# A change to a kernel

A Trainium2 kernel in raw Bass. Each change is traced through the code before it is run; then its result is given, and at the end why.

## The inputs

From the reference program:

~~~python
D_MODEL = 1024
BATCH = 1
SEQ = 1024
DEPTH = 1
DEC_BATCH = 8
DEC_SEQ = 1
PAST_LEN = 1024
PAGE_SIZE = 128
CHUNK = 128
A_GROUPS = 8
A_GROUP_DIM = 64
A_WIDTH = A_GROUPS * A_GROUP_DIM
HEAD_DIM = 64
HEADS_PER_GROUP = 4
DILATION_GROUPS = ((128, 1), (512, 4), (2048, 16))
N_DGROUPS = len(DILATION_GROUPS)
B_QK_WIDTH = N_DGROUPS * HEADS_PER_GROUP * HEAD_DIM
B_OUT_WIDTH = HEADS_PER_GROUP * HEAD_DIM
ROPE_THETA = 10000.0
IN_SPLITS = (A_WIDTH, 2 * A_WIDTH, 2 * A_WIDTH + B_QK_WIDTH, 2 * A_WIDTH + 2 * B_QK_WIDTH,
             2 * A_WIDTH + 3 * B_QK_WIDTH, 2 * A_WIDTH + 3 * B_QK_WIDTH + D_MODEL)
IN_WIDTH = 2 * A_WIDTH + 3 * B_QK_WIDTH + 2 * D_MODEL
N_EXPERT_GROUPS = 4
EXPERTS_PER_GROUP = 8
N_EXPERTS = N_EXPERT_GROUPS * EXPERTS_PER_GROUP
TOP_K = 2
D_EXPERT = 512
MOE_BLOCK = 128
EPS = 1e-6
kernel_name = 'gated_gmlp_dilated_swa_hiermoe_step'
~~~

The reference program's inputs, by name, type and shape:

~~~text
x_prompt: float32 [1, 1024, 1024]
x_sample: float32 [8, 1, 1024]
cache_kv_g0: float32 [1, 8, 128, 2, 4, 64]
cache_kv_g1: float32 [1, 8, 512, 2, 4, 64]
cache_kv_g2: float32 [1, 8, 1024, 2, 4, 64]
norm1_g: float32 [1, 1024]
w_in: float32 [1, 1024, 5376]
b_in: float32 [1, 5376]
a_ln_g: float32 [1, 512]
a_ln_b: float32 [1, 512]
w_spatial: float32 [1, 8, 128, 128]
b_spatial: float32 [1, 8, 128]
w_a_proj: float32 [1, 512, 1024]
w_b_proj: float32 [1, 256, 1024]
w_o: float32 [1, 1024, 1024]
norm2_g: float32 [1, 1024]
w_group_router: float32 [1, 1024, 4]
b_group_router: float32 [1, 4]
w_expert_router: float32 [1, 1024, 32]
b_expert_router: float32 [1, 32]
w_gate: float32 [1, 32, 1024, 512]
w_up: float32 [1, 32, 1024, 512]
w_down: float32 [1, 32, 512, 1024]
final_norm_g: float32 [1024]
~~~

## The kernel

This version passes the check below. Parts that the changes do not touch are left out, as marked.

~~~python
from contextlib import ExitStack, contextmanager
import numpy as np
import concourse.bass as bass
from concourse import mybir
from concourse.alu_op_type import AluOpType as ALU
ACT = mybir.ActivationFunctionType
F32 = mybir.dt.float32
F32R = mybir.dt.float32r
I32 = mybir.dt.int32
X = mybir.AxisListType.X
P = 128
D = 1024
KD = D // P
SEQ = 1024
NS = 8
TOK = SEQ + NS
NT = SEQ // P
TILES = NT + 1
# ... lines 19 to 25 left out
H = 4
DH = 64
HW = H * DH
SCALE = DH ** -0.5
# ... lines 30 to 36 left out
NBMAX = NE + 2 * TOK // BLK
NONE = 1 << 12
assert NONE > 2 * TOK
CW = 256
AR = HW + 2 * H
COL_U, COL_VA, COL_Q, COL_K, COL_V = 0, AW, 2 * AW, 2 * AW + NG * HW, 2 * AW + 2 * NG * HW
COL_GA = 2 * AW + 3 * NG * HW
COL_GB = COL_GA + D
ZW = COL_GB + D
CHUNKS = []
for _g in range(NG):
    CHUNKS += [("v", _g, COL_V + _g * HW), ("q", _g, COL_Q + _g * HW), ("k", _g, COL_K + _g * HW)]
# ... lines 49 to 56 left out
NTC = TOK // TC
STEPS = []
for _c in range(NC1):
    if CHUNKS[_c][0] == "u":
        STEPS += [(_c, n, j) for n in range(2) for j in range(NTC)]
    elif CHUNKS[_c][0] in "qk":
        STEPS += [(_c, n, j) for j in range(3) for n in range(2)]
    else:
        STEPS += [(_c, t, 0) for t in range(TILES)]
NSTEP = len(STEPS)
TJ = ((0, 352), (352, 704), (704, TOK))
FIRST_STEP = [min(i for i, s in enumerate(STEPS) if s[0] == c) for c in range(NC1)]
# ... lines 69 to 73 left out
def rows(t):
    return P if t < NT else NS
def has_prev(g, j):
    return (g == 0 and j > 0) or (g == 1 and j % 2 == 1)
def token_cols(t):
    return slice(t * P, t * P + rows(t))
def gather_rows(ap, g):
    if g == 0:
        return ap.rearrange("(j p) c -> p j c", p=P)
    if g == 1:
        return ap.rearrange("(f p r) c -> p r f c", p=P, r=4)
    return ap.rearrange("(p r) c -> p r c", r=NT)
def perm_rows(ap, g, t):
    if g == 0:
        return ap[t * P:(t + 1) * P]
    if g == 1:
        return ap.rearrange("(i r) c -> r i c", r=4)[t // 2, (t % 2) * P:(t % 2 + 1) * P]
    return ap.rearrange("(i r) c -> r i c", r=NT)[t]
def keeps(g, t):
    return t < NT and t * P >= SEQ - KEEP[g]
def kept_rows(ap, g, t):
    first = t * P - (SEQ - KEEP[g])
    return ap[first:first + P]
KEPT_COLS = [[7], [2 * n + 1 for n in range(4)], list(range(NT))]
TURNS = []
for _g in range(NG):
# ... lines 100 to 106 stand in the diff
    return ap.rearrange("(i r) c -> r i c", r=4 if g == 1 else NT)[KEPT_COLS[g].index(n)]
def build(nc, a, out):
    ctx = ExitStack()
    with ctx:
        front = []
        def sem(name):
            front.append(nc.alloc_semaphore(name))
            return front[-1]
        def sem_b(name):
            return ctx.enter_context(nc.semaphore(name))
        def scratch(name, shape, dt=F32):
            return nc.dram_tensor(name, shape, dt, kind="Internal").ap()
        att_d = scratch("att_records", (NG, TOK, AR))
        v_d = scratch("v_rows", (NG, SEQ, HW))
        new_d = scratch("sample_qkv", (NG * 3, NS, HW))
        stat_d = scratch("sample_stats", (NG, 2, NS * H))
        gl_d = scratch("gate_logits", (2 * (NCH - NC1), P, TOK))
        x2_d = scratch("x_after_mix", (TOK, D))
        h2_d = scratch("moe_input", (TOK, D))
        ys_d = scratch("expert_rows", (2 * TOK, D))
        base = (nc.sbuf_base + 63) // 64 * 64
        top = nc.sbuf_usable_end
        class Region:
            def __init__(self, at, end=top):
                self.at, self.end = at, end
            def __call__(self, name, shape, dt=F32):
                size = int(np.prod(shape[1:])) * 4
                t = nc.alloc_sbuf_tensor_at(name, shape, dt, offset=self.at)
                self.at += (size + 31) // 32 * 32
                assert self.at <= self.end, (name, self.at, self.end)
                return t
        keep = Region(base)
        ident = keep("ident", [P, P])
# ... lines 140 to 148 left out
        hh_at = keep.at
        r0 = Region(hh_at)
        hh = r0("h_T_hi", [P, KD, TOK], F32R)
        hl = r0("h_T_lo", [P, KD, TOK], F32R)
        raw_at = r0.at
# ... lines 154 to 156 left out
        r1_at = r0.at
        psum = ctx.enter_context(nc.psum_tensor("psum", [P, 8, 512], F32))
        def bank(i):
            return psum[:, i, :]
# ... lines 161 to 177 left out
        u_at = r1.at
        uT = r1("u_T", [P, 4, TOK])
        r1b_at = r1.at
        qT = r1("q_T", [P, 2, TOK])
        kT = r1("k_T", [P, 2, TOK])
        vg = r1("v_group", [P, NT, HW])
        vn = r1("v_natural", [P, 4, HW])
        brow = r1("bias_row", [P, 2, CW])
        cs = Region(r1.at, r1.at + 12288)("cos_sin", [P, TILES, 2, 2 * DH])
        cosT, sinT = uT[:, 2], uT[:, 3]
# ... lines 188 to 193 left out
        zf = r1("z_features", [P, 3, 352])
        zs = r1("z_halves_swapped", [P, 3, 352])
        rot = r1("kept_key_rows", [P, 3, HW])
        qks = r1("sample_q_k", [NS, 2, HW])
        vsm = r1("sample_v", [NS, HW])
# ... lines 199 to 211 left out
        s_sq = sem("squares_summed")
        s_hn = sem("h_normed")
        s_hT = sem("h_transposed")
        s_hh = sem("h_hi_ready")
        s_hl = sem("h_lo_ready")
        s_w = [sem(f"w_chunk_in{i}") for i in range(2)]
        s_b = [sem(f"bias_chunk_in{i}") for i in range(2)]
        s_cs = sem("cos_sin_in")
# ... lines 220 to 223 left out
        s_fm = sem("feature_rows_ready")
        s_rp = sem("rotation_terms")
        s_zs = [sem(f"halves_swapped{i}") for i in range(3)]
        s_csT = sem("cos_sin_transposed")
        s_cst = sem("cos_sin_T_ready")
        s_rT = sem("keys_turned_back")
        s_kr = sem("key_rows_ready")
        s_qs = sem("sample_q_k_stored")
        s_vs = sem("sample_v_stored")
        s_qk = sem("qk_T_ready")
        s_ro = [sem(f"key_rows_stored{i}") for i in range(3)]
# ... lines 235 to 252 left out
        QK = [i for i, s in enumerate(STEPS) if CHUNKS[s[0]][0] in "qk"]
        QPOS = {s: n for n, s in enumerate(QK)}
        ADDED = [0]
        for i in QK:
            ADDED.append(ADDED[-1] + (2 if STEPS[i][2] == 2 else 1))
        EVICT_DVE = [i for i, s in enumerate(STEPS) if CHUNKS[s[0]][0][0] == "v"]
        DPOS = {s: n for n, s in enumerate(EVICT_DVE)}
        FPOS = {s: n for n, s in enumerate(i for i in range(NSTEP) if i not in DPOS)}
        def bias_loads(c):
            return sum(CHUNKS[n][0][0] == "v" for n in range(c % 2, c + 1, 2))
        def wait_evicted(eng, i):
            if i in DPOS:
                eng.wait_ge(s_z, DPOS[i] + 1)
            else:
                eng.wait_ge(s_fm, FPOS[i] + 1)
# ... lines 268 to 270 left out
            return n // 4 + 1
        with nc.Block() as block:
            @block.sync
            def _(sp):
                def load_x(t):
                    if t >= 3:
                        sp.wait_ge(s_hT, t - 2)
                    sp.dma_start(xin[0:rows(t), t % 3, :], x_rows[t]).then_inc(s_x[t % 3], 16)
                def load_chunk(c):
                    kind, _, col = CHUNKS[c]
                    if c >= 2:
                        sp.wait_ge(s_wl, c - 1)
                    sp.dma_start(raw[:, c % 2], w_in_v[:, :, col:col + CW]).then_inc(s_w[c % 2], 16)
                    if c < NC1 and kind[0] == "v":
                        if bias_loads(c) > 1:
                            old = max(n for n in range(c % 2, c, 2) if CHUNKS[n][0][0] == "v")
                            sp.wait_ge(s_z, DPOS[FIRST_STEP[old + 1] - 1] + 1)
                        sp.dma_start(brow[:, c % 2, :], a["b_in"][0, col:col + CW].partition_broadcast(P)) \
                          .then_inc(s_b[c % 2], 16)
                load_x(0)
                sp.dma_start(g1row[:], a["norm1_g"][0].partition_broadcast(P)).then_inc(s_const, 16)
                sp.dma_start(ident[:], a["c_ident"]).then_inc(s_const, 16)
                sp.dma_start(brows[:], a["b_in"][0].rearrange("(j p) -> j p", p=P)).then_inc(s_const, 16)
                load_x(1)
                sp.dma_start(raw[:, 0], w_in_v[:, :, CHUNKS[0][2]:CHUNKS[0][2] + CW]).then_inc(s_w[0], 16)
                load_x(2)
# ... lines 297 to 307 stand in the diff
                    c, t, _ = STEPS[i]
                    kind, g, _ = CHUNKS[c]
                    if kind == "v":
                        sp.wait_ge(s_z, DPOS[i] + 1)
                        if t == NT:
                            sp.dma_start(new_d[3 * g + 2], vsm[:]).then_inc(s_vs, 16)
                            sp.dma_start(kv_s[g][:, 1], vsm[:]).then_inc(s_vs, 16)
                        else:
                            sp.dma_start(v_d[g, t * P:(t + 1) * P], vn[:, t % 4, :]).then_inc(s_vo[t % 4], 16)
                            if keeps(g, t):
                                sp.dma_start(kept_rows(kv_p[g][:, 1], g, t), vn[:, t % 4, :]) \
                                    .then_inc(s_vo[t % 4], 16)
                def store_turned(n):
                    _, g, t = TURNS[n]
                    sp.wait_ge(s_kr, n + 1)
                    if t is None:
                        for which in range(2):
                            sp.dma_start(new_d[3 * g + which], qks[:, which, :]).then_inc(s_qs, 16)
                        sp.dma_start(kv_s[g][:, 0], qks[:, 1, :]).then_inc(s_qs, 16)
                    else:
                        m = KEPT_POS[n]
                        sp.dma_start(turned_rows(kv_p[g][:, 0], g, t), rot[:, m % 3, :]).then_inc(s_ro[m % 3], 16)
                def load_values(g):
                    for t in range(NT - 4, NT):
                        sp.wait_ge(s_vo[t % 4], 16 * v_stored(NT * g + t))
                    if g:
                        sp.wait_ge(s_pv, NT * g)
                    dst = vg[:].rearrange("p (r f) c -> p r f c", f=2) if g == 1 else vg[:]
                    sp.dma_start(dst, gather_rows(v_d[g], g)).then_inc(s_vg, 16)
                def store_record(n):
                    g, j = ATT[n]
                    sp.wait_ge(s_rec, n + 1)
                    sp.dma_start(perm_rows(att_d[g, 0:SEQ], g, j), rec[:, n % 4, :]) \
                      .then_inc(s_recd[n % 4], 16)
# ... lines 342 to 351 stand in the diff
                        if CHUNKS[c2][0] == "k" and i - 2 == FIRST_STEP[c2]:
                            load_values(CHUNKS[c2][1])
                    if i - 2 in TURN_AT:
                        store_turned(TURN_AT[i - 2])
                    if i - 4 in AT_STEP:
                        store_record(AT_STEP[i - 4])
                load_chunk(NC1 + 1)
                for s in range(3):
                    sp.wait_ge(s_ro[s], 16 * len(range(s, len(KEPT_POS), 3)))
                sp.wait_ge(s_qs, 48 * NG)
                sp.wait_ge(s_vs, 32 * NG)
                for s in range(4):
                    sp.wait_ge(s_recd[s], 16 * rec_stored(max(n for n in range(len(ATT)) if n % 4 == s)))
            @block.scalar
            def _(act):
                def h_hi(t):
                    r = rows(t)
                    act.wait_ge(s_hT, t + 1)
                    for half in range(2):
                        src = bank(3 + 2 * (t % 2) + half).rearrange("p (k q) -> p k q", k=4)[:, :, 0:r]
                        nc.scalar.copy(hh[:, 4 * half:4 * half + 4, t * P:t * P + r], src).then_inc(s_hh, 1)
                def norm_root(t):
                    r = rows(t)
                    act.wait_ge(s_x[t % 3], 16 * (t // 3 + 1))
                    if t:
                        act.wait_ge(s_sq, 2 * t)
                    nc.scalar.activation(junk[0:r, :], xin[0:r, t % 3, :], ACT.Square,
                                         accum_out=ss[0:r, t:t + 1]).then_inc(s_sq, 1)
                    act.wait_ge(s_sq, 2 * t + 1)
                    nc.scalar.activation(ss[0:r, t:t + 1], ss[0:r, t:t + 1], ACT.Sqrt, scale=1.0 / D,
                                         bias=eps[0:r, :]).then_inc(s_sq, 1)
# ... lines 383 to 387 left out
                nc.scalar.copy(bcol[:], bank(0)[:, 0:ZW // P]).then_inc(s_bcol, 1)
# ... lines 389 to 398 left out
                norm_root(2)
                h_hi(1)
                for i in range(NSTEP + 3):
                    if i + 3 < TILES:
                        norm_root(i + 3)
                    if i + 2 < TILES:
                        h_hi(i + 2)
                    if i < NSTEP and i == SPLIT_AT[STEPS[i][0]]:
                        split_hi(STEPS[i][0] + 1)
                    if i < NSTEP and CHUNKS[STEPS[i][0]][0] == "u":
                        c, n, j = STEPS[i]
                        f = 2 * CHUNKS[c][1] + n
                        act.wait_ge(s_pj, i + 1)
                        act.wait_ge(s_qk, ADDED[-1] if f >= 2 else ADDED[-3])
                        nc.scalar.activation(uT[:, f, j * TC:(j + 1) * TC], bank(i % 2)[:, 0:TC],
                                             ACT.Gelu_apprx_tanh,
                                             bias=bcol[:, COL_U // P + f:COL_U // P + f + 1]).then_inc(s_fm, 1)
                    if i in QPOS:
                        c, n, j = STEPS[i]
                        m = QPOS[i]
                        w = TJ[j][1] - TJ[j][0]
                        f = CHUNKS[c][2] // P + n
                        act.wait_ge(s_pj, i + 1)
                        if m == 0:
                            act.wait_ge(s_bcol, 1)
                        if m >= 3:
# ... lines 425 to 453 stand in the diff
                        nc.scalar.copy(probT[:, 0:H, :].rearrange("p a q -> p (a q)"), bank(5)).then_inc(s_pTa, 1)
                    if i in AT_STEP:
                        b = AT_STEP[i]
                        g, j = ATT[b]
                        k0 = 0 if has_prev(g, j) else P
                        act.wait_ge(s_nm, b + 1)
                        for h in range(H):
                            e = nc.scalar.activation(prob[:, h, k0:2 * P], prob[:, h, k0:2 * P], ACT.Exp,
                                                     bias=rec[:, b % 4, HW + h:HW + h + 1],
                                                     accum_out=rec[:, b % 4, HW + H + h:HW + H + h + 1])
                        e.then_inc(s_ex, 1)
                    if i >= 1 and i - 1 < NSTEP and CHUNKS[STEPS[i - 1][0]][0] == "va":
                        c, t, _ = STEPS[i - 1]
                        half = va[0:rows(t), t, CHUNKS[c][1] * CW:(CHUNKS[c][1] + 1) * CW]
                        act.wait_ge(s_z, DPOS[i - 1] + 1)
                        nc.scalar.activation(half, half, ACT.Gelu_apprx_tanh).then_inc(s_gelu, 1)
            @block.vector
            def _(dve):
                link = chain_of(dve, s_dve)
                nc.vector.memset(eps[:], EPS).then_inc(s_eps, 1)
                nc.vector.memset(logits[:, NT, :], 0.0).then_inc(s_eps, 1)
                dve.wait_ge(s_const, 16 * 3)
                def split_lo(c):
                    dve.wait_ge(s_wh, c + 1)
                    nc.vector.tensor_tensor(wl[:, c % 2].rearrange("p k n -> p (k n)"),
                                            raw[:, c % 2].rearrange("p k n -> p (k n)"),
                                            wh[:, c % 2].rearrange("p k n -> p (k n)").bitcast(F32),
                                            ALU.subtract).then_inc(s_wl, 1)
                def h_lo(t):
                    r = rows(t)
                    for half in range(2):
                        dve.wait_ge(s_hh, 2 * t + half + 1)
                        src = bank(3 + 2 * (t % 2) + half).rearrange("p (k q) -> p k q", k=4)[:, :, 0:r]
                        cols = slice(t * P, t * P + r)
                        ks = slice(4 * half, 4 * half + 4)
                        nc.vector.tensor_tensor(hl[:, ks, cols], src, hh[:, ks, cols].bitcast(F32),
                                                ALU.subtract).then_inc(s_hl, 1)
                def norm_rows(t):
                    r = rows(t)
                    xr = xin[0:r, t % 3, :]
                    dve.wait_ge(s_x[t % 3], 16 * (t // 3 + 1))
                    dve.wait_ge(s_sq, 2 * (t + 1))
                    rs = rstd[0:r, t:t + 1]
                    link(nc.vector.reciprocal(rs, ss[0:r, t:t + 1]))
                    nc.vector.scalar_tensor_tensor(xr, xr, rs, g1row[0:r, :], ALU.mult, ALU.mult).then_inc(s_hn, 1)
                dve.wait_ge(s_warm, 1)
                norm_rows(0)
                norm_rows(1)
                h_lo(0)
                split_lo(0)
# ... lines 504 to 509 stand in the diff
                        split_lo(STEPS[i][0] + 1)
                    if i in DPOS:
                        c, t, _ = STEPS[i]
                        kind, g, _ = CHUNKS[c]
                        r = rows(t)
                        dve.wait_ge(s_pj, i + 1)
                        dve.wait_ge(s_b[c % 2], 16 * bias_loads(c))
                        if kind == "va":
                            dst = va[0:r, t, g * CW:(g + 1) * CW]
                        elif t < NT:
                            if NT * g + t >= 4:
                                dve.wait_ge(s_vo[t % 4], 16 * v_stored(NT * g + t - 4))
                            dst = vn[:, t % 4, :]
                        else:
                            if g:
                                dve.wait_ge(s_vs, 32 * g)
                            dst = vsm[:]
                        nc.vector.tensor_tensor(dst, bank(i % 2)[0:r, 0:CW], brow[0:r, c % 2, :],
                                                ALU.add).then_inc(s_z, 1)
                    if i + 2 < TILES:
                        h_lo(i + 2)
                    if i - 1 in QPOS:
                        c, n, j = STEPS[i - 1]
                        kind, g, _ = CHUNKS[c]
                        m = QPOS[i - 1]
                        t0, t1 = TJ[j]
                        z, y = zf[:, m % 3, 0:t1 - t0], zs[:, m % 3, 0:t1 - t0]
                        to = (qT if kind == "q" else kT)[:, n, :]
                        if m == 0:
                            dve.wait_ge(s_cst, 10)
                        dve.wait_ge(s_fm, FPOS[i - 1] + 1)
                        dve.wait_ge(s_zs[m % 3], 64 * (m // 3 + 1))
                        nc.vector.tensor_tensor(z, z, cosT[:, t0:t1], ALU.mult).then_inc(s_rp, 1)
                        nc.vector.tensor_tensor(y, y, sinT[:, t0:t1], ALU.mult).then_inc(s_rp, 1)
                        dve.wait_ge(s_rp, 2 * m + 2)
                        wp = min(t1, SEQ) - t0
                        if g == 0:
                            parts = (to[:, t0:t0 + wp], z[:, 0:wp], y[:, 0:wp])
                        else:
                            nr = 4 if g == 1 else NT
                            parts = (to[:, 0:SEQ].rearrange("p (r i) -> p r i", r=nr)[:, :, t0 // nr:(t0 + wp) // nr],
# ... lines 551 to 553 left out
                        if j == 2:
                            nc.vector.tensor_tensor(to[:, SEQ:TOK], z[:, wp:wp + NS], y[:, wp:wp + NS],
                                                    ALU.add).then_inc(s_qk, 1)
                    if i >= 2 and i - 2 in AT_STEP:
                        b = AT_STEP[i - 2]
                        dve.wait_ge(s_pv, b + 1)
                        nc.vector.tensor_copy(rec[:, b % 4, 0:HW], bank(7)[:, 0:HW]).then_inc(s_rec, 1)
# ... lines 561 to 566 left out
                    if i in AT_STEP:
# ... lines 568 to 584 left out
                        nc.vector.tensor_reduce(rec[:, b % 4, HW:HW + H], prob[:, :, k0:2 * P], X, ALU.max,
                                                negate=True).then_inc(s_nm, 1)
                    if i >= 2 and i - 2 < NSTEP and CHUNKS[STEPS[i - 2][0]][:2] == ("va", 1):
                        t = STEPS[i - 2][1]
# ... lines 589 to 595 left out
            def _(pe):
                pe.wait_ge(s_const, 16 * 3)
                nc.tensor.transpose(bank(0)[:, 0:ZW // P], brows[:], ident[0:ZW // P, 0:ZW // P]).then_inc(s_bT, 1)
                def norm_T(t):
                    r = rows(t)
                    pe.wait_ge(s_hn, t + 1)
                    if t >= 2:
                        pe.wait_ge(s_hl, 2 * (t - 1))
                    for k in range(KD):
                        dst = bank(3 + 2 * (t % 2) + k // 4)[:, (k % 4) * P:(k % 4) * P + r]
                        m = nc.tensor.transpose(dst, xin[0:r, t % 3, k * P:(k + 1) * P], ident[0:r, 0:r])
                    m.then_inc(s_hT, 1)
                def fill_wait(n):
                    for _i in range(n):
                        nc.tensor.matmul(bank(7)[:, 0:P], ident[:], ident[:], start=True, stop=True)
# ... lines 611 to 614 left out
                def project(i):
                    c, t, j = STEPS[i]
                    kind, g, _ = CHUNKS[c]
                    if i < TILES:
                        pe.wait_ge(s_hl, 2 * (i + 1))
# ... lines 620 to 622 left out
                        pe.wait_ge(s_wl, c + 1)
                    if i >= 2:
                        wait_evicted(pe, i - 2)
                    for k in range(KD):
                        H_, L_ = wh[:, c % 2, k], wl[:, c % 2, k]
                        if kind == "u":
                            dst = bank(i % 2)[:, 0:TC]
                            xs = (hh[:, k, j * TC:(j + 1) * TC], hl[:, k, j * TC:(j + 1) * TC])
                            H_, L_ = H_[:, t * P:(t + 1) * P], L_[:, t * P:(t + 1) * P]
                            trio = ((H_, xs[0]), (H_, xs[1]), (L_, xs[0]))
                        elif kind in "qk":
                            t0, t1 = TJ[j]
                            dst = bank(i % 2)[:, 0:t1 - t0]
                            xs = (hh[:, k, t0:t1], hl[:, k, t0:t1])
                            H_, L_ = H_[:, t * P:(t + 1) * P], L_[:, t * P:(t + 1) * P]
                            trio = ((H_, xs[0]), (H_, xs[1]), (L_, xs[0]))
                        else:
                            dst = bank(i % 2)[0:rows(t), 0:CW]
                            xs = (hh[:, k, token_cols(t)], hl[:, k, token_cols(t)])
                            trio = ((xs[0], H_), (xs[0], L_), (xs[1], H_))
                        for n, (st, mv) in enumerate(trio):
                            m = nc.tensor.matmul(dst, st, mv, start=(k == 0 and n == 0),
                                                 stop=(k == KD - 1 and n == 2))
                    m.then_inc(s_pj, 1)
                for i in range(NSTEP + 3):
                    if i < NSTEP:
# ... lines 649 to 664 stand in the diff
                        _, g, t = TURNS[n]
                        pe.wait_ge(s_qk, 16 * (g + 1))
                        if n:
                            pe.wait_ge(s_kr, n)
                        for pair in range(2):
                            if t is None:
                                for w, of in enumerate((qT, kT)):
                                    m = nc.tensor.transpose(bank(2)[0:NS, HW * w + P * pair:HW * w + P * pair + P],
                                                            of[:, pair, SEQ:TOK], ident[:])
                            else:
                                m = nc.tensor.transpose(bank(2)[:, pair * P:(pair + 1) * P],
                                                        kT[:, pair, t * P:(t + 1) * P], ident[:])
                        m.then_inc(s_rT, 1)
                    if i >= 2 and i - 2 in AT_STEP:
                        b = AT_STEP[i - 2]
                        g, j = ATT[b]
                        pe.wait_ge(s_pTa, b + 1)
                        if j == 0:
                            pe.wait_ge(s_vg, 16 * (g + 1))
                        if has_prev(g, j):
                            pe.wait_ge(s_pTb, with_prev(b + 1))
                        if b:
                            pe.wait_ge(s_rec, b)
                        for h in range(H):
                            vcols = slice(h * DH, (h + 1) * DH)
                            m = nc.tensor.matmul(bank(7)[:, vcols], probT[:, h], vg[:, j, vcols],
# ... lines 691 to 695 left out
                    if i >= 1 and i - 1 in AT_STEP:
# ... lines 697 to 703 left out
                        for h in range(H):
                            m = nc.tensor.transpose(bank(5)[:, h * P:(h + 1) * P], prob[:, h, P:2 * P], ident[:])
                            if has_prev(g, j):
                                m = nc.tensor.transpose(bank(6)[:, h * P:(h + 1) * P], prob[:, h, 0:P], ident[:])
                        m.then_inc(s_pT, 1)
                    if i in AT_STEP:
# ... lines 710 to 715 left out
                        for h in range(H):
                            hp = slice(DH * (h % 2), DH * (h % 2) + DH)
# ... lines 718 to 721 left out
        kc = Region(r1b_at)("cached_kv", [P, NS, 2 * HW])
        e_at = r1b_at + 4 * TOK * 4
        sal = nc.alloc_sbuf_tensor_at("s_a_T_lo", [P, 4, TOK], F32R, offset=u_at)
# ... lines 725 to 732 left out
        oh_ = r3b("o_T_hi", [P, 2, TOK], F32R)
        ol_ = r3b("o_T_lo", [P, 2, TOK], F32R)
        assert r2c.at <= r3b.at
        glo_at = r3b.at
        glo = r3b("gate_logits_out", [P, 2, TOK])
        cmb_at = r3b.at
# ... lines 739 to 744 left out
        assert rm.at <= r3b.at
        ocm = r3b("combined_rows", [P, HW])
# ... lines 747 to 750 left out
        qb = Region(r3b.at)("sample_q_rows", [P, NS, HW])
        new = r3b("sample_new", [NS, 9, HW])
        sah = Region(cmb_at)("s_a_T_hi", [P, 4, TOK], F32R)
        r3 = Region(r1_at, u_at)
        us = r3("sample_values", [H, NS, HW])
# ... lines 756 to 760 left out
        assert r3.at >= r1_at + 2 * TOK * 4
        abr = r3("proj_raw", [P, 4, CW])
        prd = r3("gated_product", [P, 2, TC])
        gl = [Region(r1_at, r1_at + 2 * TOK * 4)("gate_logits_even", [P, 2, TOK]),
              Region(glo_at)("gate_logits_odd", [P, 2, TOK])]
# ... lines 766 to 769 left out
        mrg = mrg_r("merged_T", [P, KD, TOK])
# ... lines 771 to 852 left out
        def gates(pe, steps):
            for s in steps:
                u, n, j = GS[s]
                c, tok, col = NC1 + u, slice(j * TC, (j + 1) * TC), slice(n * P, (n + 1) * P)
# ... lines 857 to 864 left out
        def gate_logits(act, steps):
            for s in steps:
# ... lines 867 to 870 left out
                nc.scalar.copy(glo[:, f % 2, j * TC:(j + 1) * TC], gate_bank(s)).then_inc(s_gl, 1)
# ... lines 872 to 876 left out
        def load_unit(sp, u):
            cols = slice((u // 2) * CW, (u // 2 + 1) * CW)
            w = wa_v if u % 2 == 0 else wb_v
            sp.dma_start(abr[:, 0:proj_k(u)], w[:, :, cols]).then_inc(s_ab, 16)
        def unit_hi(act, u):
# ... lines 882 to 884 left out
            nc.scalar.copy(abh[:, u % 2, 0:proj_k(u)], abr[:, 0:proj_k(u)]).then_inc(s_abh, 1)
# ... lines 886 to 891 left out
        def wo_at(u):
            return {1: 0, 2: 1, 4: 2, 6: 3}.get(u)
        with nc.Block() as block:
            @block.sync
            def _(sp):
# ... lines 897 to 931 left out
                for g in range(NG):
# ... lines 933 to 935 left out
                    for h in range(H):
                        sp.dma_start(att_d[g, SEQ:TOK, h * DH:(h + 1) * DH],
                                     us[h:h + 1, :, h * DH:(h + 1) * DH]).then_inc(s_uso, 16)
# ... lines 939 to 962 left out
            def _(pool):
# ... lines 964 to 986 left out
                pool.dma_start(cmb[0:NS, 0, :, 0:HW], att_d[:, SEQ:TOK, 0:HW].rearrange("g b c -> b g c")) \
                    .then_inc(s_scu, 16)
            @block.scalar
            def _(act):
# ... lines 991 to 998 left out
                def copy_o(t):
                    r = rows(t)
                    cols = slice(t * P, t * P + r)
                    act.wait_ge(s_oT, t + 1)
                    nc.scalar.copy(oh_[:, :, cols], bank(6)[:, 0:2 * r].rearrange("p (a q) -> p a q", a=2)) \
                        .then_inc(s_oh, 1)
                for t in range(TILES):
# ... lines 1006 to 1008 left out
                    if t < NG:
# ... lines 1010 to 1022 left out
                        for half in range(2):
                            m = nc.scalar.copy(us[:, 4 * half:4 * half + 4, :].rearrange("p b c -> p (b c)"),
# ... lines 1025 to 1036 left out
                for half in range(2):
                    nc.scalar.copy(sah[:, 2 * half:2 * half + 2, :], uT[:, 2 * half:2 * half + 2, :]).then_inc(s_sah, 1)
                    gate_logits(act, LAST[1 + half:2 + half])
                gate_logits(act, LAST[3:])
                def wo_hi(c):
                    act.wait_ge(s_wo[c % 2], 16 * (c // 2 + 1))
                    nc.scalar.copy(woh[:, c], raw[:, c % 2]).then_inc(s_woh, 1)
                for s, (u, n, j) in enumerate(GS):
                    if n == 0 and j == 1 and u + 1 < NU:
                        unit_hi(act, u + 1)
                    if n == 1 and j == 0 and wo_at(u) is not None:
# ... lines 1048 to 1053 left out
            def _(dve):
# ... lines 1055 to 1071 left out
                for t in range(TILES):
                    r = rows(t)
                    cols = slice(t * P, t * P + r)
# ... lines 1075 to 1094 left out
                def group_scores(g):
# ... lines 1096 to 1100 left out
                    link(nc.vector.tensor_tensor(kc[0:nk, :, 0:HW], kc[0:nk, :, 0:HW], qb[0:nk], ALU.mult))
                    nc.vector.tensor_reduce(ssc[0:nk, :],
                                            kc[0:nk, :, 0:HW].rearrange("p b (h e) -> p b h e", h=H),
# ... lines 1104 to 1117 left out
                def combine(t):
                    r = rows(t)
                    if t < NT:
# ... lines 1121 to 1123 left out
                        nm, ls = rec_[:, :, HW:HW + H], rec_[:, :, HW + H:AR]
# ... lines 1125 to 1149 left out
                    u4 = rec_[:, :, 0:HW].rearrange("p g (h e) -> p g h e", h=H)
                    link(nc.vector.tensor_tensor(u4, u4, w[:, 0:NG].unsqueeze(3).to_broadcast([r, NG, H, DH]),
# ... lines 1152 to 1154 left out
                    red = nc.vector.tensor_reduce(ocm[0:r, :], rec_[:, :, 0:HW].rearrange("p g c -> p c g"),
# ... lines 1156 to 1158 left out
                    else:
                        link(red)
                        vs = new[:].rearrange("p (g w) c -> p g w c", g=NG)
                        for g in range(NG):
                            v3 = vs[:, g, 2, :].rearrange("p (h e) -> p h e", h=H)
                            link(nc.vector.tensor_tensor(v3, v3, w[:, NG + g].unsqueeze(2)
                                                         .to_broadcast([NS, H, DH]), ALU.mult))
# ... lines 1166 to 1169 left out
                for t in range(TILES + 1):
# ... lines 1171 to 1182 left out
                    if t:
                        r = rows(t - 1)
                        cols = slice((t - 1) * P, (t - 1) * P + r)
# ... lines 1186 to 1189 left out
                for half in range(2):
                    dve.wait_ge(s_sah, half + 1)
                    ms = slice(2 * half, 2 * half + 2)
# ... lines 1193 to 1199 left out
                for s, (u, n, j) in enumerate(GS):
                    if n == 0 and j == 1 and u + 1 < NU:
                        unit_lo(dve, u + 1)
                    if n == 1 and j == 1 and wo_at(u) is not None:
# ... lines 1204 to 1218 left out
            def _(pe):
                gates(pe, MIX_FIRST)
                pe.wait_ge(s_mc, 16 * 8)
                for g in range(8):
                    m = nc.tensor.transpose(bank(6 + g // 4)[:, (g % 4) * P:(g % 4 + 1) * P], wsp[:, g, :], ident[:])
# ... lines 1224 to 1238 left out
                for m4 in range(4):
                    m = nc.tensor.transpose(bank(NT % 2)[:, m4 * NS:(m4 + 1) * NS], sar[0:NS, m4 * P:(m4 + 1) * P],
                                            ident[0:NS, 0:NS])
                m.then_inc(s_mx, 1)
                for t in range(TILES):
                    if t < NG:
# ... lines 1245 to 1249 left out
                        nc.tensor.transpose(bank(4)[0:NS * H, 0:nk], ssc[0:nk, :], ident[0:nk, 0:nk]).then_inc(s_ssT, 1)
# ... lines 1251 to 1254 left out
                        nc.tensor.transpose(bank(4)[0:nk, P:P + NS * H], prs[:, 0:nk],
                                            ident[0:NS * H, 0:NS * H]).then_inc(s_spT, 1)
# ... lines 1257 to 1259 left out
                        for b in range(NS):
                            m = nc.tensor.matmul(bank(b // 2)[0:H, (b % 2) * HW:(b % 2 + 1) * HW],
                                                 spT[0:nk, b * H:(b + 1) * H], kc[0:nk, b, HW:2 * HW],
# ... lines 1263 to 1269 left out
                    for pair in range(2):
                        m = nc.tensor.transpose(bank(6)[:, pair * r:(pair + 1) * r], ocm[0:r, pair * P:(pair + 1) * P],
                                                ident[0:r, 0:r])
# ... lines 1273 to 1276 left out
                for s, (u, n, j) in enumerate(GS):
                    tok, col = slice(j * TC, (j + 1) * TC), slice(n * P, (n + 1) * P)
# ... lines 1279 to 1310 left out
        assert r5.at <= wraw_at
# ... lines 1312 to 1389 left out
        rows_at = ra.at
# ... lines 1391 to 1414 left out
        r8x = Region(r7.at, wraw_at)
# ... lines 1416 to 1490 left out
        with nc.Block() as block:
            @block.sync
            def _(sp):
# ... lines 1494 to 1549 left out
                for t in ORDER:
                    r = rows(t)
                    sp.dma_start(y1[0:r, t, :], ys_d[t * P:t * P + r]).then_inc(s_fi[t], 16)
                    sp.dma_start(y2[0:r, t, :], ys_d[TOK + t * P:TOK + t * P + r]).then_inc(s_fi[t], 16)
# ... lines 1554 to 1558 left out
            def _(pool):
# ... lines 1560 to 1567 left out
                def gather(b, buf):
# ... lines 1569 to 1577 left out
                    pool.indirect_dma_start(xg[:, buf], None, h2_d[:, :],
                                            bass.IndirectOffsetOnAxis(ap=idx[:] if later(b, 2) else tab[:, b:b + 1],
                                                                      axis=0),
                                            bounds_check=TOK - 1, oob_is_err=False).then_inc(s_xg, 16)
                def scatter(b):
# ... lines 1583 to 1591 left out
                    pool.indirect_dma_start(ys_d[:, :], bass.IndirectOffsetOnAxis(ap=odx[:], axis=0),
                                            yb[:], None, bounds_check=2 * TOK - 1,
# ... lines 1594 to 1605 left out
            def _(act):
                def tile_hi(t):
# ... lines 1608 to 1610 left out
                    nc.scalar.copy(mth[:, t % 2, :, 0:r], mrg[:, :, token_cols(t)]).then_inc(s_mth, 1)
# ... lines 1612 to 1619 left out
                def copy_T(t):
# ... lines 1621 to 1624 left out
                    for half in range(2):
                        nc.scalar.copy(h2T[:, t % 2, 4 * half:4 * half + 4, 0:r],
# ... lines 1627 to 1639 left out
                def split_hi(m, b):
                    with if_fresh(act, b):
                        e = expert_of(act, b)
                        for u in (2 * m, 2 * m + 1):
# ... lines 1644 to 1646 left out
                            nc.scalar.copy(weh[:, u], wraw[:, SLOT[u]]).then_inc(s_uh[m], 1)
# ... lines 1648 to 1661 left out
                def rows_hi(b):
                    act.wait_ge(s_xT, b + 1)
                    for half in range(2):
                        nc.scalar.copy(xTh[:, 4 * half:4 * half + 4].rearrange("p k q -> p (k q)"),
                                       bank(2 + half)).then_inc(s_xh, 1)
                def hidden_hi(b):
                    act.wait_ge(s_hT7, b + 1)
                    nc.scalar.copy(hTh[:].rearrange("p k q -> p (k q)"), bank(4)).then_inc(s_th, 1)
                def out_rows(b):
# ... lines 1671 to 1673 left out
                    for half in range(2):
                        nc.scalar.copy(yb[:, 512 * half:512 * half + 512], bank(5 + half)).then_inc(s_y, 1)
# ... lines 1676 to 1689 left out
                for u in range(2):
                    act.wait_ge(s_ui[4 + u], 16 * NE)
                    nc.scalar.copy(weh[:, u], wraw[:, SLOT[4 + u]]).then_inc(s_lh, 1)
                act.wait_ge(s_hT7, last2 + 2)
                nc.scalar.copy(xTh[:, 0:4].rearrange("p k q -> p (k q)"), bank(4)).then_inc(s_th, 1)
                out_rows(last2)
                out_rows(last2 + 1)
                for n, t in enumerate(BY_PE):
                    for c in range(2):
                        nc.scalar.mul(dg[:, n, c, :], ident[:], gate2[:, t, c:c + 1]).then_inc(s_dg, 1)
# ... lines 1700 to 1713 left out
            def _(dve):
# ... lines 1715 to 1720 left out
                def add_rows(t):
# ... lines 1722 to 1727 left out
                    for half in range(2):
                        cols = slice(512 * half, 512 * half + 512)
# ... lines 1730 to 1884 left out
                link(V.tensor_scalar(tbf[:], prod, float(TOK - NONE), -float(TOK), ALU.is_ge, ALU.mult))
# ... lines 1886 to 1937 left out
            def _(pe):
                def keep_busy(n):
                    for _i in range(n):
                        nc.tensor.matmul(bank(3)[:, 0:P], ident[:], ident[:], start=True, stop=True)
# ... lines 1942 to 1949 left out
                def rows_turned(t):
# ... lines 1951 to 1954 left out
                    for k in range(KD):
                        m = nc.tensor.transpose(bank(4 + k // 4)[:, (k % 4) * P:(k % 4) * P + r],
                                                x2[0:r, t % 2, k * P:(k + 1) * P], ident[0:r, 0:r])
# ... lines 1958 to 2004 left out
                strict, incl = cbef[0:NE, 0:NE], ident[0:NE, 0:NE]
# ... lines 2006 to 2021 left out
                def rows_T(b, buf):
# ... lines 2023 to 2025 left out
                    for k in range(KD):
                        m = nc.tensor.transpose(bank(2 + k // 4)[:, (k % 4) * P:(k % 4 + 1) * P],
                                                xg[:, buf, k * P:(k + 1) * P], ident[:])
                    m.then_inc(s_xT, 1)
                def gate_up(m_, b):
# ... lines 2031 to 2033 left out
                    for u in range(2):
# ... lines 2035 to 2037 left out
                        for k in range(4):
                            cols = slice(512 * k, 512 * k + 512)
# ... lines 2040 to 2045 left out
                def hidden_T(b):
# ... lines 2047 to 2049 left out
                    for k in range(4):
                        m = nc.tensor.transpose(bank(4)[:, k * P:(k + 1) * P], hid[:, k * P:(k + 1) * P], ident[:])
                    m.then_inc(s_hT7, 1)
                def down(b, halves=range(2), last=False):
# ... lines 2054 to 2059 left out
                    for u in halves:
# ... lines 2061 to 2064 left out
                        at = u if last else 4 + u
                        for k in range(2):
                            for half in range(2):
                                cols = slice(1024 * k + 512 * half, 1024 * k + 512 * half + 512)
                                h_, l_ = weh[:, at, cols], wel[:, at, cols]
# ... lines 2070 to 2091 left out
                for n, t in enumerate(BY_PE):
# ... lines 2093 to 2096 left out
                    for half in range(2):
                        cols = slice(512 * half, 512 * half + 512)
                        dst = bank(2 * (n % 2) + half)
                        nc.tensor.matmul(dst, ident[:], x_row(t)[:, cols], start=True, stop=False)
# ... lines 2101 to 2107 left out
_OUTS = [(1, SEQ, D), (NS, 1, D)] + [(1, 1, KEEP[g], 2, H, DH) for g in range(NG)] + \
        [(1, NS, 1, 2, H, DH)] * NG + [(1, NS, 1, AW)]
def _constants():
# ... lines 2111 to 2116 left out
    inv = (f(1.0) / (f(10000.0) ** (np.arange(DH // 2, dtype=f) * f(2.0 / DH)))).astype(f)
    table = np.zeros((NG, TILES, P, 2 * DH), f)
    tokens = np.arange(SEQ)
    for g, d in enumerate((1, 4, NT)):
# ... lines 2121 to 2124 left out
        table[g] = np.concatenate([cos, cos, -sin, sin], axis=1).reshape(TILES, P, 2 * DH)
    c["c_rope"] = table
# ... lines 2127 to 2132 left out
    c["c_valid"] = (token < TOK).astype(f)
    number = np.stack([np.stack([token, token], 1), np.stack([token, token + TOK], 1)], 1) - NONE
    c["c_number"] = (number * (token < TOK)[:, None, None]).astype(f)
# ... lines 2136 to 2149 left out
~~~

## The check

Each version is built for the chip and then run in the instruction-level simulator with its race detector on. The run must end, and the outputs must be finite and agree with the reference within bounds. A version can fail by a data race, a semaphore race, a deadlock, NaN or inf, wrong values, a read of memory that it has not written, or a refusal by the build. The simulator fills memory that was never written with NaN and refuses most reads of bytes that still belong to an earlier tile.

## Change 1, to the kernel above

~~~diff
--- before.py
+++ after.py
@@ -100,7 +100,7 @@
     TURNS += [(FIRST_STEP[4 * _g + 3] + 1 + _n, _g, _t) for _n, _t in enumerate([None] + KEPT_COLS[_g])]
 TURN_AT = {at: n for n, (at, _, _) in enumerate(TURNS)}
 KEPT_POS = {n: m for m, n in enumerate(n for n, (_, _, t) in enumerate(TURNS) if t is not None)}
-COS_AT = 6
+COS_AT = {7: ((0, 2), (1, 7)), 8: ((2, 3), (3, 4), (4, 5))}
 def turned_rows(ap, g, n):
     if g == 0:
         return ap
@@ -297,11 +297,6 @@
                 sp.dma_start(raw[:, 1], w_in_v[:, :, CHUNKS[1][2]:CHUNKS[1][2] + CW]).then_inc(s_w[1], 16)
                 sp.dma_start(brow[:, 0], a["b_in"][0, CHUNKS[0][2]:CHUNKS[0][2] + CW].partition_broadcast(P)) \
                   .then_inc(s_b[0], 16)
-                for w in range(2):
-                    for half in range(2):
-                        sp.dma_start(cs[:, :, w, DH * half:DH * half + DH],
-                                     a["c_rope"][0].rearrange("t p c -> p t c")[:, :, DH * w:DH * w + DH]) \
-                          .then_inc(s_cs, 16)
                 sp.dma_start(mask[:], a["c_mask"]).then_inc(s_mask, 16)
                 sp.dma_start(mask2[:], a["c_mask2"]).then_inc(s_mask, 16)
                 def store_rows(i):
@@ -342,10 +337,23 @@
                 for i in range(NSTEP + 3):
                     if i + 3 < TILES:
                         load_x(i + 3)
+                    if i == 1:
+                        for w in range(2):
+                            for half in range(2):
+                                sp.dma_start(cs[:, :, w, DH * half:DH * half + DH],
+                                             a["c_rope"][0].rearrange("t p c -> p t c")[:, :, DH * w:DH * w + DH]) \
+                                  .then_inc(s_cs, 16)
                     c = STEPS[i][0] if i < NSTEP else None
                     if i < NSTEP and i == FIRST_STEP[c]:
                         if 1 <= c and c + 1 <= NC1:
                             load_chunk(c + 1)
+                    if i in QPOS:
+                        m = QPOS[i]
+                        w = TJ[STEPS[i][2]][1] - TJ[STEPS[i][2]][0]
+                        sp.wait_ge(s_fm, FPOS[i] + 1)
+                        for q in range(4):
+                            to, of = slice(32 * q, 32 * q + 32), slice(32 * (q ^ 1), 32 * (q ^ 1) + 32)
+                            sp.dma_start(zs[to, m % 3, 0:w], zf[of, m % 3, 0:w]).then_inc(s_zs[m % 3], 16)
                     if 2 <= i < NSTEP + 2:
                         store_rows(i - 2)
                         c2, t2, _ = STEPS[i - 2]
@@ -425,29 +433,6 @@
                             act.wait_ge(s_qk, ADDED[m - 2])
                         nc.scalar.activation(zf[:, m % 3, 0:w], bank(i % 2)[:, 0:w], ACT.Identity,
                                              bias=bcol[:, f:f + 1]).then_inc(s_fm, 1)
-                        act.wait_ge(s_fm, FPOS[i] + 1)
-                        for q in range(4):
-                            to, of = slice(32 * q, 32 * q + 32), slice(32 * (q ^ 1), 32 * (q ^ 1) + 32)
-                            nc.scalar.dma_start(zs[to, m % 3, 0:w], zf[of, m % 3, 0:w]).then_inc(s_zs[m % 3], 16)
-                    if 0 <= i - 1 - COS_AT < 5:
-                        f = i - 1 - COS_AT
-                        w = min(2 * P, TOK - 2 * P * f)
-                        act.wait_ge(s_csT, f + 1)
-                        nc.scalar.copy(cosT[:, 2 * P * f:2 * P * f + w], bank(2)[:, 0:w]).then_inc(s_cst, 1)
-                        nc.scalar.copy(sinT[:, 2 * P * f:2 * P * f + w], bank(2)[:, 2 * P:2 * P + w]).then_inc(s_cst, 1)
-                    if i - 1 in TURN_AT:
-                        n = TURN_AT[i - 1]
-                        _, g, t = TURNS[n]
-                        act.wait_ge(s_rT, n + 1)
-                        if t is None:
-                            if g:
-                                act.wait_ge(s_qs, 48 * g)
-                            nc.scalar.copy(qks[:].rearrange("p w c -> p (w c)"), bank(2)[0:NS, :]).then_inc(s_kr, 1)
-                        else:
-                            m = KEPT_POS[n]
-                            if m >= 3:
-                                act.wait_ge(s_ro[m % 3], 16 * (m // 3))
-                            nc.scalar.copy(rot[:, m % 3, :], bank(2)[:, 0:HW]).then_inc(s_kr, 1)
                     if i >= 1 and i - 1 in AT_STEP:
                         b = AT_STEP[i - 1]
                         act.wait_ge(s_pT, b + 1)
@@ -504,6 +489,28 @@
                 norm_rows(2)
                 h_lo(1)
                 for i in range(NSTEP + 3):
+                    for f, at in COS_AT.get(i - 1, ()):
+                        w = min(2 * P, TOK - 2 * P * f)
+                        if f == 0:
+                            dve.wait_ge(s_hT, TILES)
+                            dve.wait_ge(s_sq, 2 * TILES)
+                        dve.wait_ge(s_csT, f + 1)
+                        nc.vector.tensor_copy(cosT[:, 2 * P * f:2 * P * f + w], bank(at)[:, 0:w]).then_inc(s_cst, 1)
+                        nc.vector.tensor_copy(sinT[:, 2 * P * f:2 * P * f + w],
+                                              bank(at)[:, 2 * P:2 * P + w]).then_inc(s_cst, 1)
+                    if i - 1 in TURN_AT:
+                        n = TURN_AT[i - 1]
+                        _, g, t = TURNS[n]
+                        dve.wait_ge(s_rT, n + 1)
+                        if t is None:
+                            if g:
+                                dve.wait_ge(s_qs, 48 * g)
+                            nc.vector.tensor_copy(qks[:].rearrange("p w c -> p (w c)"), bank(2)[0:NS, :]).then_inc(s_kr, 1)
+                        else:
+                            m = KEPT_POS[n]
+                            if m >= 3:
+                                dve.wait_ge(s_ro[m % 3], 16 * (m // 3))
+                            nc.vector.tensor_copy(rot[:, m % 3, :], bank(2)[:, 0:HW]).then_inc(s_kr, 1)
                     if i + 3 < TILES:
                         norm_rows(i + 3)
                     if i < NSTEP and i == SPLIT_AT[STEPS[i][0]]:
@@ -649,16 +656,15 @@
                         project(i)
                     if i + 2 < TILES:
                         norm_T(i + 2)
-                    if 0 <= i - COS_AT < 5:
-                        f = i - COS_AT
+                    for f, b2 in COS_AT.get(i, ()):
                         pe.wait_ge(s_cs, 64)
-                        if f:
-                            pe.wait_ge(s_cst, 2 * f)
+                        if f >= 2:
+                            pe.wait_ge(s_hl, 2 * TILES)
                         for t in range(2 * f, min(2 * f + 2, TILES)):
                             rt = rows(t)
                             for w in range(2):
                                 at = 2 * P * w + P * (t - 2 * f)
-                                m = nc.tensor.transpose(bank(2)[:, at:at + rt], cs[0:rt, t, w, :], ident[0:rt, 0:rt])
+                                m = nc.tensor.transpose(bank(b2)[:, at:at + rt], cs[0:rt, t, w, :], ident[0:rt, 0:rt])
                         m.then_inc(s_csT, 1)
                     if i in TURN_AT:
                         n = TURN_AT[i]
~~~

### Trace

1. Hunks in order.
 - `COS_AT` becomes a dict: step 7 holds (f=0, bank 2) and (f=1, bank 7); step 8 holds f=2,3,4 in banks 3,4,5.
 - SP: the four `cs` loads (`s_cs`) move from before the loop to `i == 1`.
 - SP: the `zs` swap DMAs (`s_zs`) arrive from the ACT queue, after a wait on `s_fm`.
 - ACT: loses those DMAs, the cos/sin copies (`s_csT`, `s_cst`) and the turned-key copies (`s_rT`, `s_qs`, `s_ro`, `s_kr`).
 - DVE: gains both sets of copies at the head of an iteration, plus waits on `s_hT` and `s_sq`.
 - PE: writes the chosen bank, drops the `s_cst` wait and adds `s_hl` for f>=2.

2. Steps: chunk 0 is v, so it takes 9 steps, 0 to 8. Chunk q takes steps 9 to 14 and k takes 15 to 20. The first `QPOS` step is 9, and its DVE addition is at i=10.

3. Does the later `cs` load arrive in time, and over free bytes? SP issues it at i=1, after `load_x(4)`, which waits `s_hT` 2. That value comes from the early `norm_T` calls. PE waits `s_cs` 64 at step 7, the full count of four DMAs. The old load had no wait at all, so the region held nothing live at the start. Overlap with `zf` is also excluded: the old PE read `cs` at step 10 for f=4, while ACT wrote `zf` at step 9 with no ordering between them. That would have raced in the passing version. In time, and over free bytes.

4. PE at step 7: f=0 writes bank 2 and f=1 writes bank 7. Bank 2 has no printed earlier writer. Bank 7 was written only by `fill_wait` on PE, and PE writes land in issue order. At step 8, f=2,3,4 go to banks 3,4,5, last used by `norm_T(8)` (3,4) and `norm_T(7)` (5,6). ACT reads them in `h_hi` and DVE in `h_lo`. `pe.wait_ge(s_hl, 2 * TILES)` is 18, the last `h_lo` increment, and each `h_lo` waited `s_hh`. Both readers are finished. The Trainium skill's PSUM page makes two engines on one bank × quadrant a collision whatever the columns, so this wait is needed, and it covers it.

5. Column sums: for f=0 to 3, w=256, with cos at 0:256 and sin at 256:512. For f=4, w=1032-1024=8; t=8 has 8 rows, written at 0:8 and 256:264. DVE reads exactly those. `s_csT` rises once per f to 5, and the DVE waits are 1..5. `s_cst` gets 10 in total, matching `dve.wait_ge(s_cst, 10)` at m=0. That wait also orders the same-engine read of the cos tables.

6. May DVE write `cosT`, `sinT` (uT[:,2:4]) at i=8? The new waits suggest that `xin` lies there; the layout lines are left out. `s_hT` 9 means that PE has read every `xin`, and it follows every `s_hn`, so the DVE reads of `xin` and `g1row` are finished too. `s_sq` 18 covers all ACT Square and Sqrt work, and that work waited for every `s_x` load. ACT previously had the same cover from `h_hi(8)` at its i=6. Nothing printed is uncovered.

7. Could DVE stall for ever there? At i=8 it needs PE step 7: `project(7)` needs `s_hl` 16 (DVE i=5) and eviction of step 5. `s_hT` 9 comes from PE i=6, fed by `norm_rows(8)` at DVE i=5. At i=9 DVE needs PE step 8: `s_hl` 18 (DVE i=6) and eviction of step 6. Neither asks for DVE work at or beyond the waiting point.

8. Later users of those banks: turn 0 on bank 2 waits `s_qk` 16, which follows `s_cst` 10 on DVE. The first bank-7 product waits `s_pTa`, which reaches back through the DVE `s_nm`. The score and transpose banks likewise come after the DVE additions. One doubt remains: could `fill_wait` be called inside `project` at step 8 or 9, while DVE reads bank 7? Lines 620 to 622 are left out, and no printed line does so.

9. `zs` on SP. Middle trip m=3 (step 12, slot 0): ACT waits `s_qk` `ADDED[1]`, the addition of m=0, then writes `zf` and increments `s_fm`. SP waits `FPOS[12]+1` and writes `zs` slot 0. The previous DVE use of slot 0 is therefore ordered through ACT. DVE waits `s_zs` 64*(m//3+1): 64 for m=0, 128 for m=3. The m=3 DMAs cannot start before m=0's 64 was consumed, so counts from different trips do not mix. The full count is awaited, as the skill's DMA page demands. The DMAs read `zf` before DVE multiplies it in place.

10. Can SP be held by something that itself needs a later swap? At iteration i, SP waits `s_fm(i)`, which needs PE `project(i)` and the DVE addition of m-3 at iteration i-2, fed by the SP swap at i-3. `store_rows(i-2)` needs DVE i-2. `store_turned` for T=i-2 needs `s_kr` from DVE T+1=i-1. `store_record` for s=i-4 needs DVE i-2. All trail.
 The suspicious one is `load_values(g)` at `FIRST_STEP[k]+2`, which waits `s_pv` 8g. Scores of group g-1 read `qT`, which the q additions of g overwrite beginning at q+1, so their steps must be over about then. The products follow two steps later, near q+3, against the SP wait at q+8. The exact `AT_STEP` lines are left out, but this dependence bounds them.

11. A record slot freed at SP iteration s+4 may be wanted by DVE at s+4. Before that store SP waits only for earlier DVE work, at the latest `s_kr` from s+3. No cycle.

12. Turned keys on DVE: turn n at T, with T=FIRST_STEP+1 for n=0. PE waits `s_qk` 16(g+1); each of q and k gives 4+4=8, so 16 per group, reached at DVE iteration FIRST_STEP. DVE copies at T+1 after `s_rT`. PE waits `s_kr` n before rewriting bank 2. `rot` slot m%3 waits 16*(m//3), with the store of m-3 issued at SP T-1, well before DVE T+1. `qks` waits 48g. Last, for g=2: the eight kept tiles are in order, and SP's closing counts still hold. Copies from PSUM to SBUF in fp32 are legal on VectorE, and [8,512] matches `qks`.

13. Removed ACT waits: `s_csT`, `s_rT`, `s_ro` and `s_qs` served the copies now on DVE, and `s_fm` the swap DMAs now on SP. ACT's later in-place work on `prob` follows `s_nm`, and `uT` f>=2 still waits `ADDED[-1]`.

14. Forecast: no printed fault emerges. The riskiest new access is the DVE write of `cosT`/`sinT` over startup buffers, closed by `dve.wait_ge(s_hT, TILES)` and `dve.wait_ge(s_sq, 2 * TILES)`. Next is bank 3/4/5 reuse, closed by `s_hl` 18. Residual doubt lies in unseen fills on bank 7 and the attention schedule. A pass is expected.

Verdict before the run: it passes the check (chance of passing: 84 in 100).

### Result

The version passed the check.

## Why change 1 passed

A near version failed with a data race:

~~~text
RaceCondition: Single-core race (core 0)
WRITE(u_T_65) without proper synchronization with prior op READ(x_in_83) which is Activation instruction #34, but this WRITE is only synchronized with Activation instructions through #33.
Prior Instruction I-583 : ACT Activation wait:S[squares_summed]>=16 out=[dt.float32@square_junk_85_set:[[1024, 8], [1, 1024]], dt.float32@square_sums_57_set+8:[[9, 8], [1, 1]]] in=[dt.float32@x_in_83_set+2048:[[3072, 8], [1, 1024]], 0, 1, 0] func=ActivationFunctionType.Square  update:S[squares_summed]++1
[cut]
~~~

From that version to this one (the hunks that bear on the fault; one other is left out):

~~~diff
--- before.py
+++ after.py
@@ -101,5 +101,5 @@
 TURN_AT = {at: n for n, (at, _, _) in enumerate(TURNS)}
 KEPT_POS = {n: m for m, n in enumerate(n for n, (_, _, t) in enumerate(TURNS) if t is not None)}
-COS_AT = 4
+COS_AT = {7: ((0, 2), (1, 7)), 8: ((2, 3), (3, 4), (4, 5))}
 def turned_rows(ap, g, n):
     if g == 0:
@@ -490,10 +490,13 @@
                 h_lo(1)
                 for i in range(NSTEP + 3):
-                    if 0 <= i - 1 - COS_AT < 5:
-                        f = i - 1 - COS_AT
+                    for f, at in COS_AT.get(i - 1, ()):
                         w = min(2 * P, TOK - 2 * P * f)
+                        if f == 0:
+                            dve.wait_ge(s_hT, TILES)
+                            dve.wait_ge(s_sq, 2 * TILES)
                         dve.wait_ge(s_csT, f + 1)
-                        nc.vector.tensor_copy(cosT[:, 2 * P * f:2 * P * f + w], bank(2)[:, 0:w]).then_inc(s_cst, 1)
-                        nc.vector.tensor_copy(sinT[:, 2 * P * f:2 * P * f + w], bank(2)[:, 2 * P:2 * P + w]).then_inc(s_cst, 1)
+                        nc.vector.tensor_copy(cosT[:, 2 * P * f:2 * P * f + w], bank(at)[:, 0:w]).then_inc(s_cst, 1)
+                        nc.vector.tensor_copy(sinT[:, 2 * P * f:2 * P * f + w],
+                                              bank(at)[:, 2 * P:2 * P + w]).then_inc(s_cst, 1)
                     if i - 1 in TURN_AT:
                         n = TURN_AT[i - 1]
~~~

The likeliest place to break is the `cosT`/`sinT` write over startup buffers. `cosT, sinT = uT[:, 2], uT[:, 3]`, and the message shows that `u_T` shares bytes with `x_in`.

In the near version `COS_AT = 4` put DVE's first copy at i=5, ahead of `norm_rows(8)` in the same iteration. DVE had then waited for `s_sq` 16 only. ACT's Square of tile 8 starts at `squares_summed` >= 16, reads 8 rows of `x_in` slot 2 (offset 2048), and raises the count to 17. `s_csT` does not cover it. The message names exactly this read, Activation #34, with DVE ordered only through #33. The copy is likely f=0; the message does not name it.

Here `COS_AT` 7 puts the copy at i=8, after `norm_rows(8)` at i=5 has waited for `s_sq` 18. `dve.wait_ge(s_sq, 2 * TILES)` states that bound again, and `dve.wait_ge(s_hT, TILES)` covers the PE reads. In the kernel before change 1, ACT wrote the tables itself at i=7, after its own `norm_root(8)` and after `h_hi(8)` had waited for `s_hT` 9.

The rule, from the message: a write needs order after the other engine's last read of the bytes. Banks 3 to 5 are kept by `s_hl` 18, which `project(8)` already waits for at step 8 and `pe.wait_ge(s_hl, 2 * TILES)` states again.

On a chip. No chip run of this version is shown, and a pass in the simulator leaves that open.

The trace in hindsight. The forecast was right. Step 6 decided it: it asked whether DVE may write `cosT`/`sinT` over `xin`, and closed it with `s_hT` 9 and `s_sq` 18; the near version's race confirms that overlap. Two steps are false in part. Step 3 says that nothing ordered the old PE read of `cs` for f=4 after ACT's `zf` write at step 9; the old `pe.wait_ge(s_cst, 2 * f)` asked for 8, which ACT reached at its i=10, after that write, so an overlap would have given wrong values rather than a race, and the pass of the old version still speaks against it. Step 4 calls the explicit `s_hl` wait needed, but `project(8)` waits for the same 18 just before it; only the order is needed. Steps 6 and 14 credit the explicit waits, while `norm_rows(8)` at i=5 already supplies `s_sq` 18, and `h_lo(8)` at i=6 reaches `s_hT` 9 through `s_hh` 18; removing the explicit waits was not run. Step 6 inferred the overlap with the layout left out. Steps 8, 10 and 11 also rested on left-out lines, the fill calls and the attention schedule; the pass settles those doubts for the simulator only.

To carry over. When a copy moves to another engine and its destination shares bytes with startup buffers, recount what the new engine has waited for at that iteration against the old engine's last read, since the old engine's own waits no longer protect it.
